# A change to a kernel

A Trainium2 kernel in raw Bass. Each change is traced through the code before it is run; then its result is given, and at the end why.

## The inputs

From the reference program:

~~~python
D_MODEL = 1024
BATCH = 1
SEQ = 256
DEPTH = 2
N_MIXERS = 4
N_PER_MIXER = tuple((DEPTH - m + N_MIXERS - 1) // N_MIXERS for m in range(N_MIXERS))
PLE_DIM = 256
ROPE_THETA = 10000.0
EPS = 1e-6
Q_BLOCK = 128
D_FF = (-((-8 * D_MODEL) // 3) + 255) // 256 * 256
GLA_HEADS = 4
GLA_DK = D_MODEL // 2
GLA_DV = D_MODEL
GLA_HK = GLA_DK // GLA_HEADS
GLA_HV = GLA_DV // GLA_HEADS
GLA_RANK = 16
GLA_TAU = 16.0
GLA_CHUNK = 64
GLA_IN = 2 * GLA_DK + 2 * GLA_DV + 2 * GLA_RANK
DIFF_HEAD_DIM = 64
DIFF_HEADS = D_MODEL // (2 * DIFF_HEAD_DIM)
DIFF_IN = 3 * D_MODEL
SSD_D_INNER = 2 * D_MODEL
SSD_HEAD_DIM = 64
SSD_HEADS = SSD_D_INNER // SSD_HEAD_DIM
SSD_GROUPS = 8
SSD_STATE = 128
SSD_CONV = 5
SSD_CHUNK = 128
SSD_CONV_DIM = SSD_D_INNER + 2 * SSD_GROUPS * SSD_STATE
SSD_IN = SSD_D_INNER + SSD_CONV_DIM + 2 * SSD_HEADS
DIL_PAIRS = ((128, 1), (512, 4), (2048, 16))
DIL_GROUPS = len(DIL_PAIRS)
DIL_HEADS = 16
DIL_HEAD_DIM = 64
DIL_WIDTH = DIL_HEADS * DIL_HEAD_DIM
def setup_inputs(seed=0):
    out = dict(first_inputs(seed))
    for name, value in second_inputs(seed + 1).items():
        if name != "x":
            out[name + "_2"] = value
    return out
def setup_inputs(seed=0):
    import zlib
    import numpy as np
    out = dict(_drawn_inputs(seed))
    spreads = {}
    factors = {'ple_norm': 4.369,
     'gla_b_gate_f': 8.0,
     'gla_b_gate_b': 8.0,
     'diff_lam_q1': 4.683,
     'diff_lam_k1': 6.922,
     'diff_lam_q2': 3.745,
     'diff_lam_k2': 6.36,
     'norm_g_2': 4.069,
     'q_norm_g_2': 8.0,
     'k_norm_g_2': 8.0}
    for name, (base, spread) in spreads.items():
        noise = np.random.default_rng([zlib.crc32(name.encode()), seed]).standard_normal(out[name].shape)
        drawn = base * np.exp(spread * noise) if base else spread * noise
        out[name] = jnp.asarray(drawn.astype(out[name].dtype))
    for name, factor in factors.items():
        out[name] = (out[name] * factor).astype(out[name].dtype)
    return out
~~~

## The kernel

This version passes the check below. Parts that the changes do not touch are left out, as marked.

~~~python
import math
from contextlib import ExitStack
import numpy as np
import concourse.bass as bass
from concourse import mybir
from concourse.alu_op_type import AluOpType as ALU
F32 = mybir.dt.float32
F32R = mybir.dt.float32r
U32 = mybir.dt.uint32
ACT = mybir.ActivationFunctionType
AXX = mybir.AxisListType.X
P = 128
SEQ, D = 256, 1024
TT = SEQ // P
KT = D // P
NW = 512
EPS = 1e-6
FF = (-((-8 * D) // 3) + 255) // 256 * 256
FKT = FF // P
FT = FF // 256
# ... lines 21 to 28 left out
DF_H, DF_HD = 8, 64
LAMBDA_INIT = 0.8 - 0.6 * math.exp(-0.3)
MB_H, MB_HD = 16, 64
CONV_K = 3
IN, OUT = KT // 2, [KT // 4] * 4
# ... lines 34 to 51 left out
for _n in TILES:
    END.append(END[-1] + _n)
UNITS = END[-1]
# ... lines 55 to 61 stand in the diff
PIECES = ("gla0 q0", "gla0 q1", "gla1 q0", "gla1 q1", "mix0 h1", "mix0 q0", "mix0 q1", "ple0 q0", "ple0 q1", "gate0 t0", "gate0 t1", "df q1", "mix1 h1", "mix1 q0", "mix1 q1", "ple1 q0", "ple1 q1", "gate1 t0", "gate1 t1",
          "cv q0", "cv q1", "mb h1", "mb q0", "mb q1")
GATE_ORDER = ((0, 0), (0, 1), (1, 0), (0, 2), (0, 3))
# ... lines 65 to 158 left out
C_NORM, C_GLA, C_DF, C_QG, C_KG, C_CONV, N_COLS = 0, 64, 66, 67, 68, 69, 69 + KT * CONV_K
K_ID, K_TRI, K_MASK, K_COS, K_SIN, K_DIST, N_CONST = 0, 128, 384, 640, 768, 896, 896 + 384
R_GQ, R_GK, R_LAM, N_ROWS = 0, 128, 256, 512
T_BANKS = (4, 5, 6, 7)
# ... lines 163 to 168 left out
class Count:
    def __init__(self, sem):
        self.sem, self.value = sem, {}
    def up(self, name, by=1):
        self.value[name] = self.value.get(name, 0) + by
        return self.value[name]
    def wait(self, eng, name, value):
        if value > 0:
            eng.wait_ge(self.sem(name), value)
def build(nc, stream, x, p, cols_d, rows_d, consts_d, wgate_d, out):
    ctx = ExitStack()
    with ctx:
        def sb(name, shape, dt=F32, scope=ctx):
            return scope.enter_context(nc.sbuf_tensor(name, shape, dt))
        sems = {}
        def sem(name):
            if name not in sems:
                sems[name] = ctx.enter_context(nc.semaphore(name))
            return sems[name]
        bank = [ctx.enter_context(nc.psum_tensor(f"bank{b}", [P, NW], F32)) for b in range(8)]
# ... lines 189 to 194 left out
        X = (sb("x_hi", [P, KT, SEQ], F32R), sb("x_lo", [P, KT, SEQ], F32R))
        Y = (sb("y_hi", [P, KT, SEQ], F32R), sb("y_lo", [P, KT, SEQ], F32R))
        PT = (sb("p_hi", [P, 2, SEQ], F32R), sb("p_lo", [P, 2, SEQ], F32R))
        p_tok = sb("p_tok", [P, 2, TT, PLE])
        cols = sb("cols", [P, N_COLS])
# ... lines 200 to 208 left out
        ident = consts[:, K_ID:K_ID + P]
# ... lines 210 to 221 left out
        warm, zR = gr[:, 0, 0:SEQ], gr[:, 0, SEQ:2 * SEQ]
# ... lines 223 to 225 left out
        wz = sb("gla_wz", [P, KT, 2, 2 * GLA_R], F32R, scope=s)
# ... lines 227 to 253 left out
        dsq65 = sb("df_sq", [P, TT, 8, DF_HD + 1], scope=s)
# ... lines 255 to 270 left out
        dsq = dsq65[:, :, :, :].rearrange("p t a e -> p t (a e)")
# ... lines 272 to 275 left out
        cu = sb("cv_u", [P, 2, SEQ + CONV_K - 1], scope=s)
# ... lines 277 to 282 left out
        msq65 = sb("mb_sq", [P, TT, 8, MB_HD + 1], scope=s)
        mzT = msq65[:, 0, :, :].rearrange("p a e -> p (a e)")[:, 0:NW]
        mT = sb("mb_qkT", [P, 2, KT, SEQ], scope=s)
        mv = sb("mb_v", [P, TT, D], scope=s)
        mz = sb("mb_z", [P, TT, D], scope=s)
        moT = sb("mb_oT", [P, KT, SEQ], scope=s)
# ... lines 289 to 292 left out
        mss = sb("mb_ss", [P, 3, TT * 8], scope=s)
        mstat = sb("mb_stat", [P, 2, 4], scope=s)
        msum = sb("mb_sum", [P, TT, MB_H], scope=s)
# ... lines 296 to 301 stand in the diff
        DF_Y_BANK = (7, 7, 4, 5)
        DF_T_BANK = (7, 6)
        def p_parts(n, k):
# ... lines 305 to 323 left out
        def gla_gain(kt):
            return cols[:, C_GLA + kt % 2:C_GLA + kt % 2 + 1]
# ... lines 326 to 329 left out
        ffn_dram = nc.dram_tensor("ffn_blocks", (2 * FT, P, NW), F32, kind="Internal").ap()
        block = ctx.enter_context(nc.Block())
        def layer(n):
# ... lines 333 to 344 stand in the diff
                sp.dma_start(wg[32 * g:32 * g + GLA_R, :], wgate_d[g // 2 * GLA_R:(g // 2 + 1) * GLA_R, at])\
                    .then_inc(sem("wg_in"), 16)
                sp.dma_start(wg[32 * g + GLA_R:32 * g + GLA_R + 1, :], wgate_d[32:33, at]).then_inc(sem("wg_in"), 16)
# ... lines 348 to 351 left out
            for tile in PAIRED + (DF_IN,):
                for n, (t, k) in enumerate(order_of(tile)):
                    SOURCE[END[tile] + n] = END[tile] + (KT // 2) * t + k
# ... lines 355 to 358 left out
            def fetch(lo, hi):
                for n in range(lo, hi):
# ... lines 361 to 364 left out
                    sp.wait_ge(sem(f"raw{n % PACE}"), 16 * (n // PACE))
                    sp.dma_start(raw[:, n % SLOTS, :], stream[SOURCE[n]]).then_inc(sem(f"raw{n % PACE}"), 16)
            def middle(n, tin):
                for t in range(FT):
# ... lines 369 to 372 left out
                    c.up(f"ffn_out{par}", 16)
# ... lines 374 to 416 left out
            fetch(PACE, 2 * PACE + 1)
            fetch(2 * PACE + 1, SLOTS + 3)
# ... lines 419 to 466 left out
        def _(pool):
            c = Count(sem)
            def step(ins):
                ins.then_inc(sem("pool_step"), 1)
                c.wait(pool, "pool_step", c.up("pool_step"))
            def power(src, mean, dst, n, scale, eps=EPS):
# ... lines 473 to 478 left out
            def df_tables():
                cos = consts[:, K_COS:K_COS + 2 * DF_HD].rearrange("p (t e) -> p t e", t=TT)
                sin = consts[:, K_SIN:K_SIN + 2 * DF_HD].rearrange("p (t e) -> p t e", t=TT)
                half = DF_HD // 2
# ... lines 483 to 485 left out
                gk = rows[:, R_GK:R_GK + 2 * DF_HD]
                step(nc.gpsimd.tensor_scalar(gk, gk, DF_HD ** 0.5, 0.0, ALU.mult, ALU.add))
                for w in range(2):
                    for m in range(2):
                        g = rows[:, (R_GQ, R_GK)[w] + m * DF_HD:(R_GQ, R_GK)[w] + (m + 1) * DF_HD]
                        lo, hi = m * DF_HD, (m + 1) * DF_HD
                        nc.gpsimd.tensor_tensor(rot[:, w, 0, :, lo:hi], cos, g.unsqueeze(1).to_broadcast([P, TT, DF_HD]),
                                                ALU.mult)
                        nc.gpsimd.tensor_tensor(rot[:, w, 1, :, lo:lo + half], sin[:, :, 0:half],
                                                g[:, half:DF_HD].unsqueeze(1).to_broadcast([P, TT, half]), ALU.mult)
                        nc.gpsimd.tensor_tensor(rot[:, w, 1, :, lo + half:hi], sin[:, :, half:DF_HD],
                                                g[:, 0:half].unsqueeze(1).to_broadcast([P, TT, half]), ALU.mult)\
                            .then_inc(sem("df_rot"), 1)
            step(nc.gpsimd.memset(ident, 0.0))
            nc.gpsimd.affine_select(ident, ident, pattern=[[-1, P]], compare_op=ALU.not_equal, fill=1.0, base=0,
                                    channel_multiplier=1).then_inc(sem("ident"), 1)
            nc.gpsimd.memset(neg_half[:, :], -0.5).then_inc(sem("pool_step"), 1)
            c.wait(pool, "pool_step", c.up("pool_step"))
# ... lines 504 to 567 left out
        def _(act):
# ... lines 569 to 571 left out
            def split_to(end):
                for u in range(pos[0], min(end, UNITS)):
                    c.wait(act, f"raw{u % PACE}", 16 * (u // PACE + 1))
# ... lines 575 to 578 left out
            def lhs_hi(dst, gain, banks, kt0=None):
                kt0 = 2 * (banks[0] - T_BANKS[0]) if kt0 is None else kt0
                for n, b in enumerate(banks):
                    c.wait(act, "lhs_filled", c.up("lhs_filled"))
# ... lines 583 to 586 left out
                    last.then_inc(sem("lhs_hi"), 1)
            def norm_gain(j):
                return lambda kt: cols[:, C_NORM + j * KT + kt:C_NORM + j * KT + kt + 1]
# ... lines 590 to 596 left out
            def mixer_lhs(j, dst, out):
                split_to(END[out + 4] - 1 + AHEAD + 1)
                lhs_hi(dst, norm_gain(j), (4,))
                squares(j, 0)
                pair_hi(norm_gain(j), dst, f"mix{(j - 1) // 3} h1", 2)
# ... lines 602 to 604 left out
            def second_hi(j, dst, name, base):
                split_to(base + 8)
                for q in range(2):
                    pair_hi(norm_gain(j), dst, f"{name} q{q}", 4 + 2 * q)
# ... lines 609 to 613 left out
            def square(j, half, t):
# ... lines 615 to 617 left out
                c.up("stats")
            def next_lhs(j, dst, tile):
                first = tile + 1
                split_to(END[first] + 2 + AHEAD)
                lhs_hi(dst, norm_gain(j), (4,))
                squares(j, 0)
                split_to(END[first + 1] + 1 + AHEAD)
                pair_hi(norm_gain(j), dst, "mb h1", 2)
                squares(j, 1)
                second_hi(j, dst, "mb", END[first + 1])
            def evacuate(tile, j, dst, width, signal, func=ACT.Copy, scale=None):
                act.wait_ge(sem("rstd"), j + 1)
                c.wait(act, "w_used", done_at(tile))
# ... lines 631 to 636 stand in the diff
            def head_squares(tile, j, sq, n, sig_ss, signal):
                for k in range(TT):
                    if n:
                        act.wait_ge(sem(sig_ss), TT * (n - 1) + k + 1)
                    A(sq[:, k, :, 0:DF_HD], bank[2 * (tile % 2) + k][:, :].rearrange("p (a e) -> p a e", a=8), ACT.Square,
# ... lines 642 to 647 left out
            A(wz[:, :, 0, :], raw[:, 0, 0:Z_COLS].rearrange("p (k n) -> p k n", k=KT), ACT.Copy)\
                .then_inc(sem("w_hi"), 1)
            pos[0] = 2
            act.wait_ge(sem("cols_in"), 16)
            c.up("lhs_filled")
            for n in range(1, KT // 2):
                split_to(n + 2 if n < 3 else n + 1)
# ... lines 655 to 660 stand in the diff
            def gla_tile(t):
                half = slice((t - 3) // 2 * NW, ((t - 3) // 2 + 1) * NW)
                if t == 3:
# ... lines 664 to 668 left out
            for u, step, arg in gla_order("act"):
# ... lines 670 to 692 left out
                elif step == "out":
                    act.wait_ge(sem("gla_head"), arg + 1)
                    for t in range(TT):
# ... lines 696 to 698 left out
                        c.up("gla_sq")
                elif step == "yhi":
                    pair_hi(gla_gain, Y, f"gla{arg // 2} q{arg % 2}", 2 * arg)
            def ffn(n, src):
# ... lines 703 to 705 left out
                def tile(t):
                    split_to(done_at(t) + AHEAD)
                    c.wait(act, "w_used", done_at(t))
                    for k in range(TT):
                        A(sg[:, (t - tin) % 2, k, :], bank[2 * (t % 2) + k][:, 0:256], ACT.Silu,
                          scale=rstd[:, j, k:k + 1]).then_inc(sem("ffn_silu"), 1)
                        c.up("ffn_silu")
# ... lines 713 to 727 left out
                for kt in range(4):
                    A(src[0][:, kt, :].rearrange("p (t i b) -> p t i b", t=TT, b=B),
                      hland[:, :, :].rearrange("p i (k t b) -> p k t i b", k=4, t=TT)[:, kt], ACT.Copy,
                      scale=norm_gain(j)(kt)).then_inc(sem("h_hi"), 1)
# ... lines 732 to 734 left out
                pair_hi(norm_gain(j), src, f"ple{n} q0", 4)
                pair_hi(norm_gain(j), src, f"ple{n} q1", 6)
                A(spare[:, n:n + 1], cols[:, 0:1], ACT.Sigmoid)
                act.wait_ge(sem("rstd"), j + 1)
                for half in range(2):
# ... lines 740 to 748 left out
                    if half == 0:
                        split_to(END[t + 2] + 2 + AHEAD)
                        squares(j + 1, 0)
                        for k in range(TT):
                            act.wait_ge(sem(f"g_land{k}"), 16 * turn(f"gate{n} t{k}"))
                            for kt in range(4):
                                last = A((Y if src is X else X)[0][:, kt, k * P:(k + 1) * P].rearrange("p (i b) -> p i b", b=B),
                                         sland[:, k, :, kt * B:(kt + 1) * B], ACT.Copy, scale=norm_gain(j + 1)(kt))
# ... lines 757 to 759 left out
                if n == 0:
                    lhs_hi(Y, norm_gain(j + 1), (6,))
                squares(j + 1, 1)
                if n == 0:
                    split_to(END[DF_IN] + 2 + AHEAD)
                    pair_hi(norm_gain(j + 1), Y, "df q1", 6)
                if n == 1:
                    second_hi(j + 1, X, "cv", END[CV_IN] - 1)
            ffn(0, X)
            def df_tile(t):
# ... lines 770 to 774 left out
                head_squares(DF_IN + t, 3, dsq65, t, "df_ss", "df_sq")
# ... lines 776 to 800 left out
            def df_out(hd):
# ... lines 802 to 812 left out
                A(osq[:, :, 2 * (n % 2):2 * (n % 2) + 2, P], dstat[:, 2 * n:2 * n + 2, 8:10].rearrange("p a q -> p q a"),
                  ACT.Square, scale=by * EPS ** 0.5).then_inc(sem("df_osq"), 1)
# ... lines 815 to 913 left out
        def _(dve):
# ... lines 915 to 917 left out
            def split_to(end):
                for u in range(pos[0], min(end, UNITS)):
                    c.wait(dve, "w_hi", u + 1)
                    V.tensor_tensor(wlo[:, u % SLOTS, :], raw[:, u % SLOTS, :],
                                    whi[:, u % RING, :].bitcast(F32), ALU.subtract).then_inc(sem("w_lo"), 1)
                pos[0] = max(pos[0], min(end, UNITS))
            def lhs_lo(dst, gain, banks, kt0=None):
                kt0 = 2 * (banks[0] - T_BANKS[0]) if kt0 is None else kt0
                for n, b in enumerate(banks):
                    c.wait(dve, "lhs_hi", c.up("lhs_hi"))
                    kt = kt0 + 2 * n
                    if gain is None:
                        V.tensor_tensor(dst[1][:, kt:kt + 2, :], bank[b][:, :].rearrange("p (k s) -> p k s", k=2),
                                        dst[0][:, kt:kt + 2, :].bitcast(F32), ALU.subtract)\
                            .then_inc(sem("lhs"), 1)
                        continue
                    for k in range(2):
                        last = V.scalar_tensor_tensor(dst[1][:, kt + k, :], bank[b][:, k * SEQ:(k + 1) * SEQ],
                                                      gain(kt + k), dst[0][:, kt + k, :].bitcast(F32),
                                                      ALU.mult, ALU.subtract)
                    last.then_inc(sem("lhs"), 1)
            def norm_gain(j):
                return lambda kt: cols[:, C_NORM + j * KT + kt:C_NORM + j * KT + kt + 1]
# ... lines 941 to 957 left out
            def pair_lo(gain, dst, name, kt0):
                n = piece(name)
                for k in range(2):
                    kt = kt0 + k
                    dve.wait_ge(sem("g_hi"), 2 * n + k + 1)
                    for t in range(TT):
                        at = slice(t * P, (t + 1) * P)
                        part = landed(name).rearrange("p i (k t b) -> p k t i b", k=2, t=TT)[:, k, t]
                        last = V.scalar_tensor_tensor(dst[1][:, kt, at].rearrange("p (i b) -> p i b", b=B), part,
                                                      gain(kt),
                                                      dst[0][:, kt, at].bitcast(F32).rearrange("p (i b) -> p i b", b=B),
                                                      ALU.mult, ALU.subtract)
# ... lines 970 to 973 left out
            def second_lo(j, dst, name, base):
                split_to(base + 8)
                for q in range(2):
                    pair_lo(norm_gain(j), dst, f"{name} q{q}", 4 + 2 * q)
                dve.wait_ge(sem("g_lhs"), piece(f"{name} q1") + 1)
            def parts_out(out, j, dst):
# ... lines 980 to 982 left out
                lhs_lo(dst, norm_gain(j), (4,))
# ... lines 984 to 986 left out
                pair_lo(norm_gain(j), dst, name + " h1", 2)
                pair_blk(name + " q1", news, 6, False)
                second_lo(j, dst, f"mix{(j - 1) // 3}", END[out + 4])
            V.memset(warm[:, :], 0.0).then_inc(sem("warm"), 1)
# ... lines 991 to 996 left out
            dve.wait_ge(sem("ident"), 1)
            dve.wait_ge(sem("gla_spread"), 1)
            for part in (0, 32):
                for d in range(2):
                    V.tensor_copy(spread[part:part + 32, d * 64:(d + 1) * 64].rearrange("p (t n) -> p t n", t=TT)[:, :, 0:GLA_R],
                                  ident[part:part + 32, part + d * GLA_R:part + (d + 1) * GLA_R].unsqueeze(1)
                                  .to_broadcast([32, TT, GLA_R])).then_inc(sem("gla_spread"), 1)
# ... lines 1004 to 1016 stand in the diff
                    pos[0] = 2
                    dve.wait_ge(sem("w_hi"), 2)
                    V.tensor_tensor(wz[:, :, 1, :], raw[:, 0, 0:Z_COLS].rearrange("p (k n) -> p k n", k=KT),
                                    wz[:, :, 0, :].bitcast(F32), ALU.subtract).then_inc(sem("w_lo"), 1)
# ... lines 1021 to 1072 left out
            for u, step, arg in gla_order("dve"):
                split_to(u + 1 if step in ("zT", "z4") else u + AHEAD - 2 if step == "tile" else u + AHEAD)
                if step == "zT":
                    dve.wait_ge(sem("rstd"), 1)
                    for t in range(TT):
                        V.tensor_scalar(gtmp[:, t, 0:P], ident, rstd[:, 0, t:t + 1], None, ALU.mult)\
# ... lines 1079 to 1098 left out
                elif step == "gates":
                    for g in range(4):
                        dve.wait_ge(sem("gla_pre"), g + 1)
                        V.tensor_scalar(gtmp[:, g, :].bitcast(U32), bank[T_BANKS[g]][:, :].bitcast(U32), 0x80000000, None,
                                        ALU.bitwise_or).then_inc(sem("gla_abs"), 1)
                elif step == "ln":
                    for g in (2 * arg, 2 * arg + 1):
                        dve.wait_ge(sem("gla_ln"), g + 1)
                        V.scalar_tensor_tensor(la4[:, g, :], bank[T_BANKS[g]][:, :], 0.0, gtmp[:, g, :],
                                               ALU.min, ALU.subtract).then_inc(sem("gla_la"), 1)
# ... lines 1109 to 1128 left out
            parts_out(GLA_OUT, 1, X)
            def ffn(n, src):
                tin, tout, tple = layer(n)
                j = 3 * n + 1
                def product(t):
                    split_to(done_at(t) + AHEAD)
                    for k in range(TT):
                        c.wait(dve, "ffn_silu", c.up("ffn_silu"))
# ... lines 1137 to 1141 left out
                        c.up("ffn_mid")
                    blocks(t)
                def blocks(t):
# ... lines 1145 to 1150 left out
                    c.up(f"ffn_out{par}", 16)
# ... lines 1152 to 1157 left out
                def parts(t, kt, at):
# ... lines 1159 to 1163 left out
                    c.wait(dve, f"ffn_land{par}", c.up(f"ffn_land{par}", 16))
                    V.tensor_scalar(rows_of(0), src_ap, 1.0, None, ALU.mult).then_inc(sem("ffn_hi"), 1)
                    c.wait(dve, "ffn_hi", c.up("ffn_hi"))
                    V.tensor_tensor(rows_of(1), src_ap, rows_of(0).bitcast(F32), ALU.subtract)\
# ... lines 1168 to 1179 left out
                for k in range(2):
                    dve.wait_ge(sem("pT_hi"), 2 * n + k + 1)
                    V.tensor_tensor(PT[1][:, k, :].rearrange("p (t i b) -> p t i b", t=TT, b=B), p_parts(n, k),
                                    PT[0][:, k, :].bitcast(F32).rearrange("p (t i b) -> p t i b", t=TT, b=B),
                                    ALU.subtract).then_inc(sem("pT"), 1)
# ... lines 1185 to 1191 left out
                for kt in range(4):
                    dve.wait_ge(sem("h_hi"), 4 * n + kt + 1)
                    for t in range(TT):
                        at = slice(t * P, (t + 1) * P)
                        last = V.scalar_tensor_tensor(src[1][:, kt, at].rearrange("p (i b) -> p i b", b=B), h_parts(kt, t),
                                                      norm_gain(j)(kt),
                                                      src[0][:, kt, at].bitcast(F32).rearrange("p (i b) -> p i b", b=B),
                                                      ALU.mult, ALU.subtract)
# ... lines 1200 to 1213 left out
                pair_lo(norm_gain(j), src, f"ple{n} q0", 4)
                pair_lo(norm_gain(j), src, f"ple{n} q1", 6)
                for half in range(2):
# ... lines 1217 to 1232 left out
                    dst = Y if src is X else X
                    if half == 0:
                        split_to(END[t + 2] + 2 + AHEAD)
                        for k in range(TT):
                            for kt in range(4):
                                dve.wait_ge(sem("g_hi"), 2 * piece(f"gate{n} t{k}") + kt // 2 + 1)
                                at = slice(k * P, (k + 1) * P)
                                last = V.scalar_tensor_tensor(dst[1][:, kt, at].rearrange("p (i b) -> p i b", b=B),
                                                              sland[:, k, :, kt * B:(kt + 1) * B], norm_gain(j + 1)(kt),
                                                              dst[0][:, kt, at].bitcast(F32).rearrange("p (i b) -> p i b", b=B),
                                                              ALU.mult, ALU.subtract)
                                if k == 1 and kt % 2 == 1:
                                    last.then_inc(sem("g_lhs"), 1)
                    elif n == 0:
                        pair_blk("df q1", 12 * n + 10, 6, True)
                        split_to(END[DF_IN] + AHEAD)
                        lhs_lo(dst, norm_gain(j + 1), (6,))
                        split_to(END[DF_IN] + 2 + AHEAD)
                        pair_lo(norm_gain(j + 1), dst, "df q1", 6)
                    else:
                        second_blk("cv", 12 * n + 10)
                        second_lo(j + 1, dst, "cv", END[CV_IN] - 1)
# ... lines 1255 to 1261 stand in the diff
            dve.wait_ge(sem("df_lam"), 1)
            V.tensor_reduce(lam[:, 0:2], do[:, 0, 0:2 * DF_HD].rearrange("p (a e) -> p a e", a=2), AXX, ALU.add)\
# ... lines 1264 to 1296 left out
            def df_lambda():
                dve.wait_ge(sem("df_lamexp"), 1)
                V.tensor_tensor(lam[:, 4:5], lam[:, 3:4], lam[:, 2:3], ALU.subtract).then_inc(sem("df_lam"), 1)
                dve.wait_ge(sem("df_lam"), 3)
                V.tensor_scalar(lam[:, 5:6], lam[:, 4:5], LAMBDA_INIT, None, ALU.subtract).then_inc(sem("df_lam"), 1)
# ... lines 1302 to 1329 left out
            def df_y(n):
                dve.wait_ge(sem("df_orstd"), n + 1)
                dve.wait_ge(sem("df_o"), n + 1)
                o4 = do[:, :, n * SEQ:(n + 1) * SEQ].rearrange("p q (a e) -> p q a e", a=2)
                f4 = dss[:, 2, 4 * n:4 * n + 4].rearrange("p (q a) -> p q a", q=TT)
# ... lines 1335 to 1341 stand in the diff
                    head_sums(arg, dsq65, dss, "df_sq", "df_ss", "df_rstd")
                elif step in ("rope", "more"):
                    df_rope(arg, step == "more")
# ... lines 1345 to 1355 left out
                elif step == "norm":
                    df_y(arg)
                elif step == "pair":
# ... lines 1359 to 1365 stand in the diff
                    c.wait(dve, "cv_act", c.up("cv_act"))
                    for m in range(2):
                        src = bank[2 * (t % 2) + k][:, (1 - m) * P:(2 - m) * P]
# ... lines 1369 to 1371 left out
                    c.up("cv_prod")
            def conv_blocks(t):
# ... lines 1374 to 1378 left out
                c.up(f"cv_out{par}", 16)
            def conv_parts(t, blk, at, last=False):
                par = (t - CV_IN) % 2
                split_to(at + AHEAD)
                if last:
                    dve.wait_ge(sem("cv_T_filled"), 1)
                    part = [bank[T_BANKS[par]][:, m * SEQ:(m + 1) * SEQ].rearrange("p (t i b) -> p t i b", t=TT, b=B)
                            for m in range(2)]
                else:
                    c.wait(dve, f"cv_land{par}", c.up(f"cv_land{par}", 16))
                    part = [cland[:, par, :, :].rearrange("p i (m t b) -> p m t i b", m=2, t=TT)[:, m] for m in range(2)]
                def tap(k):
                    return cols[:, bass.ds(blk * CONV_K + (C_CONV + k), 1)]
                def step(ins):
                    ins.then_inc(sem("cv_step"), 1)
                    c.wait(dve, "cv_step", c.up("cv_step"))
                step(V.tensor_copy(cu[:, par, CONV_K - 1:].rearrange("p (t i b) -> p t i b", t=TT, b=B), part[0]))
                step(V.tensor_scalar(cc[:, 0, :], cu[:, par, 0:SEQ], tap(0), None, ALU.mult))
                step(V.scalar_tensor_tensor(cc[:, 1, :], cu[:, par, 1:SEQ + 1], tap(1), cc[:, 0, :],
                                            ALU.mult, ALU.add))
                step(V.scalar_tensor_tensor(cc[:, 2, :], cu[:, par, 2:SEQ + 2], tap(2), cc[:, 1, :],
                                            ALU.mult, ALU.add))
                step(V.tensor_tensor(*(cc[:, n, :].rearrange("p (t i b) -> p t i b", t=TT, b=B) for n in (3, 2)), part[1],
                                     ALU.mult))
# ... lines 1403 to 1409 stand in the diff
                conv_product(t)
                conv_blocks(t)
                conv_parts(t - 1, t - 1 - CV_IN, END[t + 1] + (3 if t == CV_IN + 1 else 1))
# ... lines 1413 to 1421 left out
            split_to(END[CV_OUT] + 6 + AHEAD)
            lhs_lo(X, norm_gain(7), (4,))
            residual(CV_OUT + 1, 1)
# ... lines 1425 to 1434 stand in the diff
                if hd >= 2:
                    dve.wait_ge(sem("mb_exp"), TT * (hd - 1))
# ... lines 1437 to 1453 left out
            def mb_zn(g):
# ... lines 1455 to 1459 left out
                V.tensor_tensor(z4, z4, mrec[:, :, 4 * g:4 * g + 4].unsqueeze(3).to_broadcast([P, TT, 4, MB_HD]),
# ... lines 1461 to 1473 left out
            def mb_ylo(g):
                for k in (2 * g, 2 * g + 1):
                    dve.wait_ge(sem("mb_yhi"), k + 1)
                    V.tensor_tensor(Y[1][:, k, :], moT[:, k, :], Y[0][:, k, :].bitcast(F32), ALU.subtract)\
                        .then_inc(sem("mb_lhs"), 1)
            for u, step, arg in mb_order("dve"):
                split_to(u + AHEAD)
                if step == "sums":
                    head_sums(arg, msq65, mss, "mb_sq", "mb_ss", "mb_rstd")
# ... lines 1483 to 1503 left out
                dve.wait_ge(sem("last"), n + 1)
# ... lines 1505 to 1507 left out
        def _(pe):
            c = Count(sem)
            T = nc.tensor
            free = {}
            def place(w, u):
                return u % (RING if w is whi else SLOTS)
            def claim(b):
                if b in free:
                    c.wait(pe, *free[b])
            UPPER = {"lhs": ("lhs_hi", 1), "mb_lhs": ("mb_yhi", 1), "cv_lhs": ("cv_step", 6), "ffn_lhs": ("ffn_hi", 1)}
            def product(tile, lhs, signal, kt0=0, need=None, hooks=(), beside=None, part=None,
# ... lines 1519 to 1522 left out
                for k in range(n) if only is None else (only,):
# ... lines 1524 to 1531 left out
                    fresh = None if need is None else need[kt0 // 2 + k]
# ... lines 1533 to 1535 left out
                        pe.wait_ge(sem("x_first"), 1)
# ... lines 1537 to 1544 left out
                    if turned:
                        turned_unit(u, pair, k, kt0 + 2 * k, lhs, upper, fresh, n, inside)
                        continue
                    if u == UNITS - 1:
                        last_unit(u, pair, k, kt0 + 2 * k, lhs, n)
# ... lines 1550 to 1552 left out
                    for turn, (t, kk, i) in enumerate(order):
# ... lines 1554 to 1559 left out
                        last = T.matmul(bank[pair + t][:, :],
                                        lhs[a][:, kt, t * P:(t + 1) * P],
# ... lines 1562 to 1565 left out
                if signal is not None:
                    for t in range(TT):
                        free[pair + t] = (signal, c.up(signal))
            def last_unit(u, pair, k, kt, lhs, n):
                c.wait(pe, "w_lo", u + 1)
                for m, (t, lo, hi) in enumerate(LAST):
# ... lines 1572 to 1574 left out
                    for kk in range(2):
                        for i, a, w in ((0, 0, whi), (1, 0, wlo), (2, 1, whi)):
                            last = T.matmul(bank[b][:, 0:hi - lo], lhs[a][:, kt + kk, t * P:(t + 1) * P],
                                            w[:, place(w, u), kk * NW + lo:kk * NW + hi],
                                            start=t == 1 and kk == i == 0, stop=kk == 1 and i == 2)
                    last.then_inc(sem("last"), 1)
            def turned_unit(u, pair, k, kt, lhs, upper, fresh, n, inside):
                for i, a, w in ((0, 0, whi), (2, 1, whi), (1, 0, wlo)):
# ... lines 1583 to 1588 left out
                    for kk in range(2):
# ... lines 1590 to 1592 left out
                        for hd in range(GLA_H):
                            last = T.matmul(bank[pair + hd // 2][:, hd % 2 * SEQ:(hd % 2 + 1) * SEQ],
                                            w[:, place(w, u), kk * NW + hd * P:kk * NW + (hd + 1) * P], lhs[a][:, kt + kk, :],
# ... lines 1596 to 1598 left out
            def lhs_T(src, banks, kt0=None):
                need = []
                kt0 = 2 * (banks[0] - T_BANKS[0]) if kt0 is None else kt0
                for n, b in enumerate(banks):
                    claim(b)
                    for k in range(2):
                        for t in range(TT):
                            kt = kt0 + 2 * n + k
                            last = T.transpose(bank[b][:, k * SEQ + t * P:k * SEQ + (t + 1) * P],
                                               src[:, t, kt * P:(kt + 1) * P], ident)
                    last.then_inc(sem("lhs_filled"), 1)
                    free[b] = ("lhs", c.up("lhs"))
                    need.append(free[b])
                return need
# ... lines 1613 to 1616 left out
            def first_tiles(tile, lhs, signal, need, beside=None):
                for n, (t, k) in enumerate(order_of(tile)):
                    product(tile + t, lhs, signal if k == 3 else None, need=need if t == 0 else None,
# ... lines 1620 to 1623 left out
            def parts(tile, lhs, need, beside, version=None):
                got = []
                for n, (t, k) in enumerate(((0, 0), (1, 0), (0, 1), (1, 1))):
                    product(tile + t, lhs, None, part=0, need=need if t == 0 else None, beside=beside,
                            only=k, at=END[tile] + n)
                for t in range(2):
                    hooks = [(1, lambda: got.extend(h_T(0, version)))] if version and t == 1 else ()
                    product(tile + 2 + t, lhs, "h_new", kt0=4, part=1, need=need if t == 0 else None, beside=beside,
                            hooks=hooks)
                return got
            def chained(tile, lhs, signal, version, need=None, hooks=()):
                got = []
                product(tile, lhs, signal, need=need, hooks=hooks)
                product(tile + 1, lhs, signal, hooks=[(2, lambda: got.extend(h_T(0, version)))])
                return got
            pe.wait_ge(sem("warm"), 1)
            for n in range(WARM):
                last = T.matmul(bank[1][:, 0:SEQ], warm[:, 0:P], warm[:, :], start=True, stop=True)
            last.then_inc(sem("w_used"), 1)
            pe.wait_ge(sem("ident"), 1)
# ... lines 1644 to 1652 stand in the diff
                pe.wait_ge(sem("w_lo"), 2)
                pe.wait_ge(sem("lhs"), KT // 2)
                for kt in range(KT):
                    for a in range(2):
                        last = T.matmul(bank[6][0:4 * GLA_R, 0:SEQ], wz[:, kt, :, :].rearrange("p i n -> p (i n)"),
                                        X[a][:, kt, :], start=kt == a == 0, stop=kt == KT - 1 and a == 1)
                last.then_inc(sem("gla_z_filled"), 1)
                free[6] = ("gla_zT", 1)
            def z_factors():
                pe.wait_ge(sem("gla_diag"), 3)
                claim(4)
                for t in range(TT):
                    last = T.matmul(bank[4][:, t * P:(t + 1) * P], gtmp[:, 2, 0:P],
                                    gtmp[:, t, 0:P], start=True, stop=True)
                last.then_inc(sem("gla_factors"), 1)
                free[4] = ("gla_zT", 1)
            def z_spread():
# ... lines 1670 to 1673 left out
                T.matmul(bank[5][:, 0:SEQ], spread[:, :], zT[:, :], start=True, stop=True)\
                    .then_inc(sem("gla_z4_filled"), 1)
                free[5] = ("gla_z4", 1)
            def pre_gates():
                pe.wait_ge(sem("gla_z4"), 1)
                pe.wait_ge(sem("wg_in"), 8 * 16)
                for g in range(4):
                    claim(T_BANKS[g])
                for k in range(2):
                    for g in range(4):
                        r, hd = slice(32 * g, 32 * g + GLA_R + 1), 2 * (g % 2) + k
                        last = T.matmul(bank[T_BANKS[g]][:, k * SEQ:(k + 1) * SEQ], wg[r, hd * P:(hd + 1) * P], zR[r, :],
                                        start=True, stop=True)
                        if k == 1:
                            last.then_inc(sem("gla_pre"), 1)
                            free[T_BANKS[g]] = ("gla_la", g + 1)
            def gla_cross(d):
# ... lines 1691 to 1694 left out
                for hd in range(GLA_H):
                    last = T.matmul(bank[b][:, hd * P:(hd + 1) * P], kD[:, d, hd * SEQ + GLA_C:hd * SEQ + 3 * GLA_C],
                                    qEE[:, d, hd * P:(hd + 1) * P], start=True, stop=True)
                last.then_inc(sem("gla_cross_filled"), 1)
                free[b] = ("gla_cross", d + 1)
            def gla_scores(t):
                pe.wait_ge(sem("gla_gated"), 6)
                for d in range(2):
                    claim(S_BANK[t][d])
                    for hd in range(GLA_H):
                        for half in range(2):
                            at = slice(hd * SEQ + t * P + half * GLA_C, hd * SEQ + t * P + (half + 1) * GLA_C)
                            to = hd * P + half * GLA_C
                            T.matmul(bank[S_BANK[t][d]][half * GLA_C:(half + 1) * GLA_C, to:to + GLA_C],
                                     kE[:, d, at], qE[:, d, at], start=True, stop=True, skip_group_check=True)
                pe.wait_ge(sem("gla_kD"), 6)
                for hd in range(GLA_H):
                    for d in range(2):
# ... lines 1713 to 1715 left out
                        last = T.matmul(bank[S_BANK[t][d]][key:key + GLA_C, hd * P + query:hd * P + query + GLA_C],
                                        kD[:, d, k0:k0 + GLA_C], qE[:, d, q0:q0 + GLA_C],
                                        start=True, stop=True, skip_group_check=True)
                        if hd == GLA_H - 1:
                            last.then_inc(sem("gla_scores"), 1)
                            free[S_BANK[t][d]] = ("gla_probs", TT * t + d + 1)
            def gla_o(hd):
# ... lines 1723 to 1727 left out
                for t in range(TT):
                    at = slice(t * GLA_HV, (t + 1) * GLA_HV)
                    T.matmul(bank[b][:, at], probs[:, t, hd * P:(hd + 1) * P],
# ... lines 1731 to 1733 left out
                    last = T.matmul(bank[b][:, at], cross[:, 1 - t, hd * P:(hd + 1) * P],
                                    gv[:, 1 - t, hd * GLA_HV:(hd + 1) * GLA_HV], start=False, stop=True)
                last.then_inc(sem("gla_head"), 1)
                free[b] = ("gla_y", 2 * hd + 2)
# ... lines 1738 to 1756 left out
            product(GLA_IN + 1, X, "gla_in", need=need, beside=gla_beside, turned=True,
                    inside=lambda u: x_T(u) if u < KT // 2 else None)
            product(GLA_IN + 2, X, "gla_in", beside=gla_beside, turned=True)
            for t in range(3, 7):
                product(GLA_IN + t, X, "gla_in", beside=gla_beside)
            got = parts(GLA_OUT, Y, gla_halves, gla_beside, 1)
            def ffn(n, src, got):
                tin, tout, tple = layer(n)
                other = Y if src is X else X
# ... lines 1766 to 1770 left out
                need = [("ffn_lhs", FT * n + k + 1) for k in range(FT)]
                product(tout, M, "h_new", need=need)
# ... lines 1773 to 1775 left out
                for at, (t, k) in enumerate(GATE_ORDER):
                    product(tple + t, PT if t else src, "ple_gated" if t else "ple_sig" if k == 3 else None,
                            need=[("pT", 2 * (n + 1))] if t else more2, only=k, at=END[tple] + at)
# ... lines 1779 to 1783 left out
                c.up("h_new", 4)
                return half1
            half = ffn(0, X, got)
# ... lines 1787 to 1978 left out
def _constants():
    i = np.arange(P)
    same = (i[:, None] // GLA_C) == (i[None, :] // GLA_C)
    up = same & (i[:, None] <= i[None, :])
# ... lines 1983 to 1994 left out
def kernel(**inputs):
# ... lines 1996 to 2013 left out
    cols = np.concatenate(
# ... lines 2015 to 2032 left out
~~~

## The check

Each version is built for the chip and then run in the instruction-level simulator with its race detector on. The run must end, and the outputs must be finite and agree with the reference within bounds. A version can fail by a data race, a semaphore race, a deadlock, NaN or inf, wrong values, a read of memory that it has not written, or a refusal by the build. The simulator fills memory that was never written with NaN and refuses most reads of bytes that still belong to an earlier tile.

## Change 1, to the kernel above

~~~diff
--- before.py
+++ after.py
@@ -55,7 +55,7 @@
 Z_COLS = 2 * GLA_R * KT
 PACE, SLOTS, RING = 4, 12, 8
 Z_AT = 4
-WARM, KEEP = 4, 2
+WARM = 3
 AHEAD = 6
 PAIRED = (FFN_IN0, FFN_IN1, CV_IN, MB_IN)
 LAST = ((0, 0, NW), (1, 0, NW // 2), (1, NW // 2, NW))
@@ -296,6 +296,7 @@
         mrec = sb("mb_rec", [P, TT, MB_H], scope=s)
         s.close()
         O_BANK = (4, 7, 4, 7)
+        X0_BANK = (3, 4)
         X_BANK = (4, 5)
         S_BANK = ((4, 5), (6, 7))
         GLA_EDGE = (0, 3)
@@ -333,12 +334,13 @@
             return (FFN_IN0, FFN_OUT0, PLE0) if n == 0 else (FFN_IN1, FFN_OUT1, PLE1)
         @block.sync
         def _(sp):
-            for n in range(KT // 2):
+            sp.dma_start(h[:, 0, 0:P], x[0:P, 0:P]).then_inc(sem("x_block"), 16)
+            sp.dma_start(cols[:, :], cols_d).then_inc(sem("cols_in"), 16)
+            sp.dma_start(h[:, :, P:2 * P], x[:, P:2 * P].rearrange("(t p) d -> p t d", p=P)).then_inc(sem("x_in0"), 16)
+            for n in range(1, KT // 2):
                 at = slice(2 * n * P, 2 * (n + 1) * P)
                 sp.dma_start(h[:, :, at], x[:, at].rearrange("(t p) d -> p t d", p=P)).then_inc(sem(f"x_in{n}"), 16)
-                if n == 0:
-                    sp.dma_start(cols[:, :], cols_d).then_inc(sem("cols_in"), 16)
-                elif n < PACE - 1:
+                if n < PACE - 1:
                     sp.dma_start(raw[:, n + 1, :], stream[n + 1]).then_inc(sem(f"raw{n + 1}"), 16)
             for g in range(4):
                 at = slice(g // 2 * GLA_K, (g // 2 + 1) * GLA_K)
@@ -631,6 +633,7 @@
                 for t in range(TT):
                     A(dst(t), bank[2 * (tile % 2) + t][:, 0:width], func,
                       scale=(scale if scale is not None else rstd[:, j, :])[:, t:t + 1]).then_inc(sem(signal), 1)
+            nc.scalar.dma_start(h[:, 1, 0:P], x[P:2 * P, 0:P]).then_inc(sem("x_block"), 16)
             nc.scalar.dma_start(raw[:, 1, 0:NW], stream[1][:, 0:NW]).then_inc(sem("raw_first"), 16)
             nc.scalar.dma_start(raw[:, 1, NW:], stream[1][:, NW:]).then_inc(sem("raw1"), 16)
             nc.scalar.dma_start(raw[:, 0, 0:Z_COLS], stream[0][:, 0:Z_COLS]).then_inc(sem("raw0"), 16)
@@ -655,6 +658,8 @@
                 lhs_hi(X, norm_gain(0), (T_BANKS[n],))
                 split_to(n + 2)
                 if n < 3:
+                    if n == 1:
+                        act.wait_ge(sem("x_block"), 2 * 16)
                     for k in (2 * n - 2, 2 * n - 1):
                         act.wait_ge(sem(f"x_in{k}"), 16)
                     squares(0, n - 1)
@@ -1004,13 +1009,19 @@
             V.memset(spread[4 * GLA_R:4 * GLA_R + 1, :].rearrange("p (g n) -> p g n", g=4)[:, :, GLA_R:GLA_R + 1], 1.0)\
                 .then_inc(sem("gla_spread"), 1)
             dve.wait_ge(sem("cols_in"), 16)
-            dve.wait_ge(sem("lhs_filled"), 1)
             for k in range(2):
-                V.tensor_scalar(X[0][:, k, :], bank[T_BANKS[0]][:, k * SEQ:(k + 1) * SEQ], norm_gain(0)(k), None,
+                dve.wait_ge(sem(("x_turned", "lhs_filled")[k]), 1)
+                V.tensor_scalar(X[0][:, k, :], bank[X0_BANK[k]][:, 0:SEQ], norm_gain(0)(k), None,
                                 ALU.mult).then_inc(sem(("x_first", "lhs_hi")[k]), 1)
             for n in range(KT // 2):
-                lhs_lo(X, norm_gain(0), (T_BANKS[n],))
-                if n == 0:
+                if n:
+                    lhs_lo(X, norm_gain(0), (T_BANKS[n],))
+                else:
+                    c.wait(dve, "lhs_hi", c.up("lhs_hi"))
+                    for k in range(2):
+                        last = V.scalar_tensor_tensor(X[1][:, k, :], bank[X0_BANK[k]][:, 0:SEQ], norm_gain(0)(k),
+                                                      X[0][:, k, :].bitcast(F32), ALU.mult, ALU.subtract)
+                    last.then_inc(sem("lhs"), 1)
                     dve.wait_ge(sem("w_hi"), 1)
                     V.tensor_tensor(wlo[:, 1, :], raw[:, 1, :], whi[:, 1, :].bitcast(F32), ALU.subtract)\
                         .then_inc(sem("w_lo"), 1)
@@ -1255,7 +1266,7 @@
             ffn(0, X)
             dve.wait_ge(sem("rows_in"), 16)
             HD2 = DF_HD // 2
-            V.memset(dsq65[:, :, :, DF_HD:DF_HD + 1], DF_HD * EPS).then_inc(sem("df_eps"), 1)
+            V.memset(dsq65[:, :, :, DF_HD:DF_HD + 1], DF_HD * EPS).then_inc(sem("dve_const"), 1)
             lrow = rows[:, R_LAM:R_LAM + 4 * DF_HD].rearrange("p (a b e) -> p a b e", a=2, b=2)
             V.tensor_tensor(do[:, 0, 0:2 * DF_HD].rearrange("p (a e) -> p a e", a=2),
                             lrow[:, :, 0, :], lrow[:, :, 1, :], ALU.mult).then_inc(sem("df_lam"), 1)
@@ -1335,7 +1346,7 @@
                 V.tensor_tensor(o4, o4, f4.unsqueeze(3).to_broadcast([P, TT, 2, P]), ALU.mult)\
                     .then_inc(sem("df_y"), 1)
             dve.wait_ge(sem("df_rot"), 4)
-            dve.wait_ge(sem("df_eps"), 1)
+            dve.wait_ge(sem("dve_const"), 1)
             for u, step, arg in df_order("dve"):
                 split_to(u + AHEAD)
                 if step == "sums":
@@ -1359,7 +1370,7 @@
                     lhs_lo(X, lambda kt: cols[:, C_DF:C_DF + 1], (DF_Y_BANK[arg],), 2 * arg)
             parts_out(DF_OUT, 4, Y)
             ffn(1, Y)
-            V.memset(cu[:, :, 0:CONV_K - 1], 0.0).then_inc(sem("cv_pad"), 1)
+            V.memset(cu[:, :, 0:CONV_K - 1], 0.0).then_inc(sem("dve_const"), 1)
             def conv_product(t):
                 split_to(done_at(t) + (3 if t == CV_IN else AHEAD))
                 for k in range(TT):
@@ -1403,7 +1414,7 @@
                 step(V.tensor_scalar(Y[0][:, bass.ds(blk, 1), :], cc[:, 3, :].unsqueeze(1), 1.0, None, ALU.mult))
                 V.tensor_tensor(Y[1][:, bass.ds(blk, 1), :], cc[:, 3, :].unsqueeze(1),
                                 Y[0][:, bass.ds(blk, 1), :].bitcast(F32), ALU.subtract).then_inc(sem("cv_lhs"), 1)
-            dve.wait_ge(sem("cv_pad"), 1)
+            dve.wait_ge(sem("dve_const"), 2)
             conv_product(CV_IN)
             conv_blocks(CV_IN)
             for t in range(CV_IN + 1, CV_IN + 3):
@@ -1425,10 +1436,10 @@
             second_blk("mb", 26)
             pair_lo(norm_gain(7), X, "mb h1", 2)
             second_lo(7, X, "mb", END[MB_IN])
-            V.memset(msq65[:, :, :, MB_HD:MB_HD + 1], MB_HD * EPS).then_inc(sem("mb_eps"), 1)
+            V.memset(msq65[:, :, :, MB_HD:MB_HD + 1], MB_HD * EPS).then_inc(sem("dve_const"), 1)
             V.tensor_copy(mgain[:, 0:1], cols[:, C_QG:C_QG + 1])
             V.tensor_scalar(mgain[:, 1:2], cols[:, C_KG:C_KG + 1], MB_HD ** 0.5, None, ALU.mult).then_inc(sem("mb_gain"), 1)
-            dve.wait_ge(sem("mb_eps"), 1)
+            dve.wait_ge(sem("dve_const"), 3)
             def mb_max(hd):
                 slope = 2.0 ** (-8.0 * (hd + 1) / MB_H)
                 dve.wait_ge(sem("mb_scores"), hd + 1)
@@ -1644,9 +1655,17 @@
             def x_T(n):
                 pe.wait_ge(sem(f"x_in{n}"), 16)
                 return lhs_T(h, (T_BANKS[n],))
-            need = x_T(0)
-            for n in range(KEEP):
-                T.matmul(bank[1][:, 0:SEQ], warm[:, 0:P], warm[:, :], start=True, stop=True)
+            for k in range(2):
+                if k == 0:
+                    pe.wait_ge(sem("x_block"), 2 * 16)
+                else:
+                    T.matmul(bank[1][:, 0:P], warm[:, 0:P], warm[:, 0:P], start=True, stop=True)
+                    pe.wait_ge(sem("x_in0"), 16)
+                for t in range(TT):
+                    last = T.transpose(bank[X0_BANK[k]][:, t * P:(t + 1) * P], h[:, t, k * P:(k + 1) * P], ident)
+                last.then_inc(sem(("x_turned", "lhs_filled")[k]), 1)
+            free[X0_BANK[0]] = free[X0_BANK[1]] = ("lhs", c.up("lhs"))
+            need = [("lhs", 1)]
             need += [("lhs", n + 1) for n in range(1, KT // 2)]
             def z_product():
                 claim(6)
~~~

### Trace

1. Hunks in order.
 a. `WARM` goes from 4 to 3 and `KEEP` disappears.
 b. `X0_BANK = (3, 4)` is new.
 c. SP: `h[:, 0, 0:P]` is loaded with `x_block`, then `cols`, then `h[:, :, P:2P]` with `x_in0`, then a loop over n = 1..3.
 d. ACT queue: a DMA into `h[:, 1, 0:P]` with `x_block`.
 e. ACT adds a wait of 32 on `x_block` before the first `squares`.
 f. DVE splits the first two X blocks over banks 3 and 4, with `x_turned` and `lhs_filled`, and writes the low part inline.
 g. `df_eps`, `cv_pad` and `mb_eps` become `dve_const`, with waits for 1, 2 and 3.
 h. PE replaces `x_T(0)` and the KEEP matmuls by two transpose pairs with one small matmul on bank 1.

2. Warm matmuls. `for n in range(WARM)` still runs (3 trips), so `last` exists and `w_used` rises once to 1, as with 4 trips. The only printed use of `KEEP` is in the removed loop. The new matmul takes `warm[:, 0:P]` for both operands and writes `bank[1][:, 0:P]`: K=128, M=128, N=128, 512 bytes per partition, inside one bank. `warm` was written by the DVE memset behind the `warm` wait. Legal and initialised.

3. Loads of h. Previously n=0 covered columns 0..255 of both token tiles. Now the areas are (t=0, 0..127) by SP, (t=1, 0..127) by ACT, and (t=0,1, 128..255) by SP. The sources are `x[0:P, 0:P]`, `x[P:2P, 0:P]` and `x[:, P:2P]` rearranged to [p, t, d]. Every source row matches its destination, and the areas are disjoint and complete. n=1 loads 256..511 and then raw slot 2 with `raw2`; n=2 loads 512..767 and then slot 3 with `raw3`; n=3 loads 768..1023 and no raw. The old `elif n < PACE - 1` gave the same two raw loads.

4. Can `x_block` be met by a partial mixture? Two DMAs on two queues each add 16. The Trainium skill's page "DMA: Bandwidth & Descriptors" warns that with two DMAs sharing a semaphore a wait at 16 can pass on mixed engine completions. Both waiters here ask for `2 * 16`, the whole total, and there is no third increment. At 32 both have landed, in either order, so the shared semaphore is sound.

5. Readers of h. PE pair k=0 reads columns 0..127 for t=0 and 1, after `x_block` 32. Pair k=1 reads 128..255 after `x_in0` 16. ACT at n=1 waits for `x_block` 32, then `x_in0` and `x_in1`, and runs `squares(0, 0)`, which needs the first 512 columns. At n=2 it waits for `x_in2` and `x_in3`. DVE reaches its later accesses after `x_turned` and `lhs_filled`, which PE raises only after those loads landed. No printed read of h escapes.

6. PE counts. k=0: two transposes fill bank 3 columns 0..255, and the second raises `x_turned` to 1. k=1: bank 4 columns 0..255, raising `lhs_filled` to 1. `c.up("lhs")` yields 1, and `need` is `[("lhs", 1)]`, then 2, 3, 4. The old `lhs_T` call also took count 1 and one `lhs_filled`. The next `x_T(1)` therefore gets 2. ACT still has its bare `c.up("lhs_filled")`, so its first wait is for 2. The counts agree.

7. DVE first blocks. k=0: wait `x_turned` 1, read bank 3 columns 0..255, write `X[0][:, 0]`, `x_first` to 1. k=1: wait `lhs_filled` 1, read bank 4 columns 0..255, write `X[0][:, 1]`, `lhs_hi` to 1. Then `c.up("lhs_hi")` gives 1 and the wait closes on the second write; the k=0 write precedes it on the FIFO engine, with that write and a wait between it and its read. The low parts read bank 3 and bank 4 at columns 0..255 with the fitting gains, and `lhs` rises once to 1. For n=1..3 `lhs_lo` asks for `lhs_hi` 2, 3, 4. The `wlo` and `wz` instructions stay inside the else branch, so they run once, for n=0, as before. Each PSUM operand is single and the output is SBUF.

8. Do PE and DVE collide on a bank? While DVE reads bank 3, PE writes bank 4, then bank 1, 5 and others. The delicate case is a product: tile parity gives `pair` 0 or 2, and if `GLA_IN + 1` is odd its turned unit writes bank 3 for `hd` 2 and 3. DVE's low read of bank 3 comes after `x_first`, so `x_first` alone would not protect it. The change records `free[3] = ("lhs", 1)`, and `claim(3)` waits for `lhs` 1, which DVE raises after its last reads of banks 3 and 4. The claim call in `product` or `turned_unit` stands in left-out lines; yet both record `free[pair + t]` for reuse, which only a claim consumes. On bank 4, `z_factors` calls `claim(4)` visibly.

9. Could that claim deadlock? `lhs` 1 needs `cols_in`, `x_turned`, `lhs_filled`, `lhs_hi` and earlier DVE set-up waits. PE issues both transpose pairs before any product. DVE's `w_hi` wait comes after the `lhs` increment. SP and ACT issue their loads without waiting on PE. No cycle forms; only some early start is lost.

10. `dve_const`. All three increments are DVE memsets. The first wait for 1 stands before `df_order`; the `cv` memset follows it in the same program and brings 2; the wait for 2 precedes the `mb` memset, which brings 3. Every increment is separated from the next by a wait, so no value can be met by the wrong memset. No old name remains in the printed lines.

11. Weighing. Counts, coverage of h, bank contents and the merged semaphore all close. The riskiest new access is DVE's late read of bank 3 against the first product of the odd pair; `free[X0_BANK[0]] = free[X0_BANK[1]] = ("lhs", c.up("lhs"))` closes it through `claim`, with the call itself unprinted. The forecast is a pass, with that bank as the remaining doubt.

Verdict before the run: it passes the check (chance of passing: 84 in 100).

### Result

The version passed the check. It also gave the right result on a Trainium2 chip.

## Why change 1 passed

A near version failed with a data race:

~~~text
PsumBankConflict: PSUM bank conflict (core 0): PE WRITE(bank4) and the earlier DVE READ(bank4) both use PSUM bank 4, partitions 0-31, and nothing orders them: the earlier instruction is DVE instruction #12 and engine PE is only synchronized with DVE instructions through #1.
[cut]
~~~

From that version to this one:

~~~diff
--- before.py
+++ after.py
@@ -297,4 +297,5 @@
         s.close()
         O_BANK = (4, 7, 4, 7)
+        X0_BANK = (3, 4)
         X_BANK = (4, 5)
         S_BANK = ((4, 5), (6, 7))
@@ -1011,9 +1012,15 @@
             for k in range(2):
                 dve.wait_ge(sem(("x_turned", "lhs_filled")[k]), 1)
-                V.tensor_scalar(X[0][:, k, :], bank[T_BANKS[0]][:, k * SEQ:(k + 1) * SEQ], norm_gain(0)(k), None,
+                V.tensor_scalar(X[0][:, k, :], bank[X0_BANK[k]][:, 0:SEQ], norm_gain(0)(k), None,
                                 ALU.mult).then_inc(sem(("x_first", "lhs_hi")[k]), 1)
             for n in range(KT // 2):
-                lhs_lo(X, norm_gain(0), (T_BANKS[n],))
-                if n == 0:
+                if n:
+                    lhs_lo(X, norm_gain(0), (T_BANKS[n],))
+                else:
+                    c.wait(dve, "lhs_hi", c.up("lhs_hi"))
+                    for k in range(2):
+                        last = V.scalar_tensor_tensor(X[1][:, k, :], bank[X0_BANK[k]][:, 0:SEQ], norm_gain(0)(k),
+                                                      X[0][:, k, :].bitcast(F32), ALU.mult, ALU.subtract)
+                    last.then_inc(sem("lhs"), 1)
                     dve.wait_ge(sem("w_hi"), 1)
                     V.tensor_tensor(wlo[:, 1, :], raw[:, 1, :], whi[:, 1, :].bitcast(F32), ALU.subtract)\
@@ -1656,8 +1663,8 @@
                     pe.wait_ge(sem("x_in0"), 16)
                 for t in range(TT):
-                    last = T.transpose(bank[4][:, k * SEQ + t * P:k * SEQ + (t + 1) * P], h[:, t, k * P:(k + 1) * P], ident)
+                    last = T.transpose(bank[X0_BANK[k]][:, t * P:(t + 1) * P], h[:, t, k * P:(k + 1) * P], ident)
                 last.then_inc(sem(("x_turned", "lhs_filled")[k]), 1)
-            free[4] = ("lhs", c.up("lhs"))
-            need = [free[4]]
+            free[X0_BANK[0]] = free[X0_BANK[1]] = ("lhs", c.up("lhs"))
+            need = [("lhs", 1)]
             need += [("lhs", n + 1) for n in range(1, KT // 2)]
             def z_product():
~~~

The easiest place to break is the early overlap. PE raises `x_turned` after the k=0 transposes, and DVE at once reads that result. PE goes on to the k=1 transposes after a small matmul on bank 1 and a wait on `x_in0`, neither of which waits for DVE. The two accesses therefore need different banks. `X0_BANK = (3, 4)` gives them: k=0 goes through `bank[X0_BANK[k]]` to bank 3, k=1 to bank 4.

The near version put both pairs into bank 4, in columns 0..255 and 256..511. Its message names a PE write and an earlier DVE read of bank 4, with PE synchronized only through DVE instruction #1. The pair is likely the k=0 `tensor_scalar` (#12) and a k=1 transpose. Disjoint columns do not help: the message and the skill page on PSUM both treat the bank, per 32-partition quadrant, as the unit. In the kernel before the change DVE waited for `lhs_filled`, raised only after all four transposes.

Later reuse rests on `free[X0_BANK[0]] = free[X0_BANK[1]] = ("lhs", c.up("lhs"))`. DVE raises `lhs` to 1 after its last reads of banks 3 and 4. The claim in `product` is in left-out lines.

The trace in hindsight. The forecast was right. Step 8 decided it with "While DVE reads bank 3, PE writes bank 4", but steps 8 and 11 put the main risk on later reuse of bank 3, not on this early overlap.
Step 8 is false in "PE writes bank 4, then bank 1, 5": the bank 1 matmul comes before the bank 4 transposes, and bank 5 is written only inside the first product, after its claim on bank 3 has waited for `lhs` 1, so not while DVE reads bank 3. Step 8 is also unsupported in "both record `free[pair + t]`": the printed line stands only in `product`, and parts of `turned_unit` are left out.
Step 5 rested on left-out lines for `squares`, and step 8 for the claim. The pass settles the doubt about bank 3 for the simulator. The chip's right result agrees, though it proves no ordering.

To carry over. When a bank's fill is split so that a reader starts on the first half, check whether every write that the producer makes before it waits for that reader goes to another bank; disjoint columns of one bank are not enough.
